# A change to a kernel

A Trainium2 kernel in Tile. Each change is traced through the code before it is run; then its result is given, and at the end why.

## The inputs

From the reference program:

~~~python
D_MODEL = 2048
BATCH = 1
SEQ = 256
DEPTH = 2
HEAD_DIM = 128
ROT_DIM = HEAD_DIM // 4
ROPE_THETA = 500000.0
NORM_EPS = 1e-6
D_FF = 4 * D_MODEL
D_PLE = 256
N_A_LAYERS = DEPTH // 2
N_B_LAYERS = DEPTH - N_A_LAYERS
QBLOCK = 128
NEG_INF = -1e30
FORCE_SCORE = 1e9
TINY = 1e-20
DILATED_GROUPS = ((128, 1), (512, 4), (2048, 16))
HEADS_PER_GROUP_A = D_MODEL // (2 * HEAD_DIM)
NSA_HEADS = D_MODEL // HEAD_DIM
NSA_KV_GROUPS = 4
CMP_LEN = 32
CMP_STRIDE = 16
CMP_HIDDEN = 2 * HEAD_DIM
SLC_LEN = 64
SLC_TOP_N = 16
WIN_LEN = 512
N_NSA_BRANCH = 3
kernel_name = "yoco_dilated_nsa_hybrid"
_drawn_inputs = setup_inputs
def setup_inputs(seed: int = 0) -> dict:
    key = jax.random.key(seed)
    ks = jax.random.split(key, 24)
    f32 = jnp.float32
    def nrm(k, shape, fan_in, scale=1.0):
        return jax.random.normal(k, shape, f32) * (scale * fan_in ** -0.5)
    def gain(k, shape):
        return 1.0 + 0.02 * jax.random.normal(k, shape, f32)
    GA = len(DILATED_GROUPS)
    a_in_cols = 3 * GA * HEADS_PER_GROUP_A * HEAD_DIM
    a_out_rows = HEADS_PER_GROUP_A * HEAD_DIM
    b_q_cols = NSA_HEADS * HEAD_DIM + N_NSA_BRANCH * NSA_HEADS
    kv_cols = 6 * NSA_KV_GROUPS * HEAD_DIM
    return {
        "x": jax.random.normal(ks[0], (BATCH, SEQ, D_MODEL), f32),
        "p": jax.random.normal(ks[1], (DEPTH, BATCH, SEQ, D_PLE), f32),
        "a_w_in": nrm(ks[2], (N_A_LAYERS, D_MODEL, a_in_cols), D_MODEL),
        "a_w_out": nrm(ks[3], (N_A_LAYERS, a_out_rows, D_MODEL), a_out_rows),
        "b_w_qg": nrm(ks[4], (N_B_LAYERS, D_MODEL, b_q_cols), D_MODEL),
        "b_w_out": nrm(ks[5], (N_B_LAYERS, NSA_HEADS * HEAD_DIM, D_MODEL), NSA_HEADS * HEAD_DIM),
        "kv_norm_g": gain(ks[6], (D_MODEL,)),
        "w_kv_shared": nrm(ks[7], (D_MODEL, kv_cols), D_MODEL),
        "cmp_pe_k": 0.1 * jax.random.normal(ks[8], (CMP_LEN, HEAD_DIM), f32),
        "cmp_w1_k": nrm(ks[9], (CMP_LEN * HEAD_DIM, CMP_HIDDEN), CMP_LEN * HEAD_DIM),
        "cmp_w2_k": nrm(ks[10], (CMP_HIDDEN, HEAD_DIM), CMP_HIDDEN, 2.0),
        "cmp_pe_v": 0.1 * jax.random.normal(ks[11], (CMP_LEN, HEAD_DIM), f32),
        "cmp_w1_v": nrm(ks[12], (CMP_LEN * HEAD_DIM, CMP_HIDDEN), CMP_LEN * HEAD_DIM),
        "cmp_w2_v": nrm(ks[13], (CMP_HIDDEN, HEAD_DIM), CMP_HIDDEN, 2.0),
        "attn_norm_g": gain(ks[14], (DEPTH, D_MODEL)),
        "mlp_norm_g": gain(ks[15], (DEPTH, D_MODEL)),
        "mlp_w1": nrm(ks[16], (DEPTH, D_MODEL, D_FF), D_MODEL),
        "mlp_w2": nrm(ks[17], (DEPTH, D_FF, D_MODEL), D_FF, 0.5),
        "ple_norm_g": gain(ks[18], (DEPTH, D_MODEL)),
        "ple_w_gate": nrm(ks[19], (DEPTH, D_MODEL, D_MODEL), D_MODEL),
        "ple_w_proj": nrm(ks[20], (DEPTH, D_PLE, D_MODEL), D_PLE, 0.5),
        "final_norm_g": gain(ks[21], (D_MODEL,)),
    }
def setup_inputs(seed=0):
    import zlib
    import numpy as np
    out = dict(_drawn_inputs(seed))
    spreads = {}
    factors = {'kv_norm_g': 6.148,
     'cmp_pe_k': 4.098,
     'attn_norm_g': 6.448,
     'mlp_norm_g': 3.634,
     'ple_norm_g': 64.0,
     'final_norm_g': 7.596,
     'cmp_pe_v': 8.0}
    for name, (base, spread) in spreads.items():
        noise = np.random.default_rng([zlib.crc32(name.encode()), seed]).standard_normal(out[name].shape)
        drawn = base * np.exp(spread * noise) if base else spread * noise
        out[name] = __import__('jax').numpy.asarray(drawn.astype(out[name].dtype))
    for name, factor in factors.items():
        out[name] = (out[name] * factor).astype(out[name].dtype)
    return out
~~~

## The kernel

This version passes the check below. Parts that the changes do not touch are left out, as marked.

~~~python
import math
from contextlib import ExitStack
import numpy as np
import concourse.bass as bass
import concourse.tile as tile
from concourse import mybir
from concourse._compat import with_exitstack
F32 = mybir.dt.float32
F32R = mybir.dt.float32r
AF = mybir.ActivationFunctionType
ALU = mybir.AluOpType
P = 128
D = 2048
T = 256
KT = D // P
DH = 128
EPS = 1e-6
SCALE = DH ** -0.5
NEG = -1e30
TINY = 1e-20
HA = 8
NGA = 3
HB = 16
GB = 4
NFB = 4
CH = 1024
ROPE_SWAP = [(j + 16) % 32 for j in range(32)]
WARM_UP = 9
UNIT_AHEAD = (0, 1, 2, 4, 5)
DMA_AHEAD = 7
SPLIT_AHEAD = 3
RAW_BUFS, HI_BUFS, LO_BUFS = 4, 6, 5
G_ATTN, G_MLP, G_PLE, G_KV, G_FIN = 0, 2, 4, 6, 7
def f32(ap):
    return ap.bitcast(F32)
def halved(ap):
    return ap.rearrange("p (h a s) -> p a h s", h=2, s=2)
def plain(ap):
    return ap.rearrange("p (a h s) -> p a h s", h=2, s=2)
class Program:
    def __init__(self):
        self.steps, self.active, self.waiting, self.after = [], [], [], []
    def op(self, fn):
        self.steps.append((None, fn))
    def chunk(self, src, fn):
        self.steps.append((src, fn))
    def collect(self, fn):
        kept, self.steps = self.steps, []
        fn()
        got, self.steps = self.steps, kept
        return got
    def advance(self):
        started, self.waiting = self.waiting, []
        going = []
        for g in self.active + started:
            try:
                (self.after if next(g) == "tensor" else going).append(g)
            except StopIteration:
                pass
        self.active = going
    def finish_tensor(self):
        after, self.after = self.after, []
        for g in after:
            self.begin(g)
    def until(self, cond):
        for _ in range(100):
            if cond():
                return
            self.advance()
            self.finish_tensor()
        raise RuntimeError("a step waits for what no earlier step makes")
    def begin(self, g):
        try:
            next(g)
            self.active.append(g)
        except StopIteration:
            pass
    def run(self, load, copy, sub):
        srcs = [s for s, _ in self.steps if s is not None]
        raw, hi, lo = {}, {}, {}
        loaded = at = copied = subbed = 0
        for src, fn in self.steps:
            if src is None:
                g = fn()
                if g is not None:
# ... lines 86 to 90 left out
            ahead = max(0, min(SPLIT_AHEAD, at - KT // 2 + 2))
            while loaded < len(srcs) and loaded <= at + DMA_AHEAD:
                if loaded >= RAW_BUFS and loaded - RAW_BUFS >= subbed:
                    break
                raw[loaded] = load(loaded, srcs[loaded])
                loaded += 1
            while copied < loaded and copied <= at + ahead + (ahead > 0):
                hi[copied] = copy(copied, raw[copied])
                copied += 1
            while subbed < copied and subbed <= at + ahead:
                lo[subbed] = sub(subbed, raw.pop(subbed), hi[subbed])
                subbed += 1
            if not starting:
                self.advance()
            self.waiting += fn(hi.pop(at), lo.pop(at)) or []
            self.finish_tensor()
            at += 1
        self.until(lambda: not self.active and not self.waiting)
@with_exitstack
def kernel_body(ctx: ExitStack, tc: tile.TileContext, a: dict, out: bass.AP):
    nc = tc.nc
    ctx.enter_context(tc.manual_schedule())
    prog = Program()
    const = ctx.enter_context(tc.tile_pool(name="const", bufs=1))
    xpool = ctx.enter_context(tc.tile_pool(name="x", bufs=1))
    stat = ctx.enter_context(tc.tile_pool(name="stat", bufs=2))
    tmp = ctx.enter_context(tc.tile_pool(name="tmp", bufs=2))
    xap = ctx.enter_context(tc.tile_pool(name="xa", bufs=KT))
    wpool = ctx.enter_context(tc.tile_pool(name="w", bufs=4))
    pspool = ctx.enter_context(tc.tile_pool(name="ps", bufs=1, space=bass.MemoryType.PSUM))
    cur = {}
    def open_pool(key):
        es = ExitStack()
        cur[key] = es.enter_context(tc.tile_pool(name=key, reuse_waits="tile", bufs=1))
        cur[key + "/es"] = es
    def close_pool(key):
        cur.pop(key)
        cur.pop(key + "/es").close()
    def bank():
        return pspool.tile([P, 512], F32, tag="mm", name="mm", bufs=4)
    def banks2():
        return pspool.tile([P, 2, 512], F32, tag="at", name="at", bufs=2)
    gains = const.tile([P, 8, KT], F32, name="gains")
    xg0 = xpool.tile([P, 2 * T + KT], F32, name="x0")
    nc.scalar.dma_start(xg0, a["xg0"])
    xp = [xg0[:, :2 * T]] + [xpool.tile([P, 2 * T], F32, name=f"x{j}") for j in range(1, KT // 2)]
    x = [xp[k // 2][:, k % 2 * T:(k % 2 + 1) * T] for k in range(KT)]
    ones = const.tile([P, P], F32, name="ones")
    nc.vector.memset(ones, 1.0)
    ident = const.tile([P, P], F32, name="ident")
    ropeC = const.tile([32, T], F32, name="ropeC")
    ropeS = const.tile([32, T], F32, name="ropeS")
    pair = const.tile([P, 64], F32, name="pair")
    warm = const.tile([P, 1], F32, name="warm")
    nc.scalar.copy(warm, ones[:, :1])
    def gain(gi, k):
        return xg0[:, 2 * T + k:2 * T + k + 1] if gi == G_ATTN else gains[:, gi, k:k + 1]
    def load_x(j, order="xTA"):
        nc.sync.dma_start(xp[j], a[order][:, j * 2 * T:(j + 1) * 2 * T])
    def load(n, src):
        t = wpool.tile([P, CH], F32, tag="raw", name="raw", bufs=RAW_BUFS)
        for c in pieces(n) if n == 0 else [slice(0, CH)]:
            nc.sync.dma_start(t[:, c], src[:, c])
        if n < KT // 2 - 1:
            load_x(n + 1)
        return t
    def pieces(n):
        return [slice(0, CH // 2), slice(CH // 2, CH)] if n < 2 else [slice(0, CH)]
    def copy(n, t):
        hi = wpool.tile([P, CH], F32R, tag="hi", name="whi", bufs=HI_BUFS)
        for i, c in enumerate(pieces(n)):
            nc.scalar.copy(hi[:, c], t[:, c])
            if n == i == 0:
                early.append(split_hi(1, G_ATTN))
        return hi
    def sub(n, t, hi):
        lo = wpool.tile([P, CH], F32R, tag="lo", name="wlo", bufs=LO_BUFS)
        for i, c in enumerate(pieces(n)):
            nc.vector.tensor_sub(lo[:, c], t[:, c], f32(hi)[:, c])
            if n == i == 0:
                split_lo(early[0], 1, G_ATTN)
                x_a0[1] = early[0]
        return lo
    early = []
    class Norm:
        def __init__(self):
            self.acc, self.n, self.done, self.r = None, 0, 0, None
        def square(self, k, eng=None):
            s = stat.tile([P, T], F32, tag="acc", name="acc") if self.n == 0 else \
                tmp.tile([P, T], F32, tag="sq", name="sq", bufs=3)
            if self.n == 0:
                self.acc = s
            if eng is None:
                nc.scalar.activation(s, x[k], AF.Square)
            else:
                eng.tensor_mul(s, x[k], x[k])
            self.n += 1
            return s
        def add(self, s, eng=None):
            if s is not self.acc:
                (eng or nc.vector).tensor_add(self.acc, self.acc, s)
            self.done += 1
        def column(self, parts, ps=None):
            if ps is None:
                ps = banks2()[:, 0, :] if parity[0] else bank()
            for j in range(2):
                for i, p in enumerate(parts):
                    nc.tensor.matmul(ps[:, j:j + 1], p[:, j * P:(j + 1) * P], ones[:, :1],
                                     start=i == 0, stop=i == len(parts) - 1)
            return ps
        def root(self, ps):
            self.v, self.z = (stat.tile([P, 2], F32, tag=n, name=n, bufs=1) for n in ("sv", "sz"))
            nc.vector.tensor_scalar(self.v, ps[:, :2], 1.0 / D, EPS, op0=ALU.mult, op1=ALU.add)
            nc.scalar.activation(self.z, self.v, AF.Sqrt)
        def invert(self, diag=True):
            v, z = self.v, self.z
            y, r = (stat.tile([P, 2], F32, tag=n, name=n, bufs=b) for n, b in (("sy", 1), ("col", 2)))
            nc.vector.reciprocal(y, z)
            nc.vector.tensor_mul(z, y, y)
            nc.vector.scalar_tensor_tensor(z, z, -0.5, v, op0=ALU.mult, op1=ALU.mult)
            nc.vector.scalar_tensor_tensor(r, z, 1.5, y, op0=ALU.add, op1=ALU.mult)
            self.col = r
            if diag:
                self.diag = stat.tile([P, T], F32, tag="diag", name="diag", bufs=1)
                for j in range(2):
                    nc.vector.tensor_scalar_mul(self.diag[:, j * P:(j + 1) * P], ident, r[:, j:j + 1])
        def spread(self, ps):
            nc.tensor.matmul(ps[:, 128:128 + T], ones, self.diag, start=True, stop=True)
            return ps[:, 128:128 + T]
        def factor(self, roped=False):
            while self.done < KT:
                yield
            yield "tensor"
            ps = self.column([self.acc])
            yield
            self.root(ps)
            yield
            self.invert()
            yield "tensor"
            rp = self.spread(ps)
            yield
            r = stat.tile([P, T], F32, tag="sr", name="sr", bufs=1)
            nc.scalar.copy(r, rp)
            if roped:
                yield
                self.rc = stat.tile([P, T], F32, tag="rc", name="rc", bufs=1)
                self.rs = stat.tile([32, T], F32, tag="rs", name="rs", bufs=1)
                nc.vector.tensor_mul(self.rs, r[:32, :], ropeS)
                nc.vector.tensor_copy(self.rc, r)
                nc.vector.tensor_mul(self.rc[:32, :], r[:32, :], ropeC)
            self.r = r
        @property
        def rb(self):
            return self.r
    def split_hi(k, gi, eng=None):
        t = xap.tile([P, 2 * T], F32R, tag="xa", name="xa")
        if eng is None:
            nc.scalar.activation(t[:, :T], x[k], AF.Identity, scale=gain(gi, k))
        else:
            eng.tensor_scalar_mul(t[:, :T], x[k], gain(gi, k))
        return t
    def split_lo(t, k, gi):
        nc.vector.scalar_tensor_tensor(t[:, T:], x[k], gain(gi, k), f32(t[:, :T]),
                                       op0=ALU.mult, op1=ALU.subtract)
    def split_x(k, gi, to, eng=None):
        t = split_hi(k, gi, eng)
        yield
        split_lo(t, k, gi)
        to[k] = t
    def renorm(k, gi, to, norm):
        t = split_hi(k, gi)
        s = norm.square(k)
        yield
        split_lo(t, k, gi)
        to[k] = t
        norm.add(s)
    def have(acts, k):
        prog.until(lambda: acts[k] is not None)
        return acts[k]
    def mm_tiles(hi, lo, tiles, run=1):
        for n in range(0, len(tiles), run):
            for ps, col, rhs, first, last in tiles[n:n + run]:
                nc.tensor.matmul(ps, hi[:, col:col + P], rhs, start=first, stop=False)
            for ps, col, rhs, first, last in tiles[n:n + run]:
                nc.tensor.matmul(ps[:, :T], lo[:, col:col + P], rhs[:, :T], start=False, stop=last)
    def sum_halves(ps):
        s = tmp.tile([P, T], F32, tag="es", name="es", bufs=4)
        nc.scalar.copy(s, ps[:, :T])
        t = tmp.tile([P, T], F32, tag="et", name="et", bufs=7)
        nc.vector.tensor_add(t, ps[:, T:], s)
        return t
    parity = [0]
    def four_banks():
        parity[0] ^= 1
        if parity[0]:
            return [bank() for _ in range(4)]
        return [p[:, i, :] for p in (banks2(), banks2()) for i in range(2)]
    def delayed(g, n):
        for _ in range(n):
            yield
        yield from g
    def quad(src, nk, acts, done, hooks=None, single_ring=False, late=False, twos=()):
        st = []
        for c in range(nk // 2):
            def step(hi, lo, c=c):
                if c == 0:
                    st.extend([bank() for _ in range(4)] if single_ring else four_banks())
                for i in range(2):
                    have(acts, 2 * c + i)
                mm_tiles(hi, lo, [(st[f], i * 512 + f * P, acts[2 * c + i], 2 * c + i == 0, 2 * c + i == nk - 1)
                                  for f in range(4) for i in range(2)], 2 if c in twos else 1)
                if c < nk // 2 - 1:
                    return []
                return [delayed(done(f, st[f]), f // 2 if late else 0) for f in range(4)]
            prog.chunk(src(c), step)
            for fn in (hooks or {}).get(c, ()):
                prog.op(fn)
    def single(src, acts, done, mid=(), ring=bank, twos=()):
        st = []
        for c in range(2):
            def step(hi, lo, c=c):
                if c == 0:
                    st.append(ring())
                tiles = []
                for i in range(8):
                    k = 8 * c + i
                    tiles.append((st[0], i * P, have(acts, k), k == 0, k == KT - 1))
                mm_tiles(hi, lo, tiles, 2 if c in twos else 1)
                return [done(st[0])] if c else []
            prog.chunk(src(c), step)
            if c == 0:
                for fn in mid:
                    prog.op(fn)
    def two_banks(mm):
        if mm:
            return [bank(), bank()]
        b = banks2()
        return [b[:, 0, :], b[:, 1, :]]
    def token_major(src, acts, done, hooks=None, ring=bank, whole=False, kt=KT, first=False):
        st = []
        for c in range(kt // 2):
# ... lines 332 to 355 left out
    def to_head(ps, norm, dst, roped, mark, late=0):
# ... lines 357 to 365 left out
        else:
            sh = tmp.tile([32, T], F32, tag="rsh", name="rsh", bufs=2)
# ... lines 368 to 371 left out
        mark()
    def split_to(dst, src):
        nc.scalar.copy(dst[:, :T], src)
        yield
        nc.vector.tensor_sub(dst[:, T:], src, f32(dst[:, :T]))
    def add_to_x(k, ps):
        nc.vector.tensor_add(x[k], ps[:, :T], x[k])
        nc.vector.tensor_add(x[k], ps[:, T:], x[k])
    def new_x():
        return [None] * KT
    def out_proj(src, nk, oT, gi, to, norm, hooks, single_ring, twos=()):
        for q in range(4):
            def done(f, ps, q=q):
                add_to_x(4 * q + f, ps)
                yield
                yield from renorm(4 * q + f, gi, to, norm)
            quad(lambda c, q=q: src[q * (nk // 2) + c], nk, oT, done, hooks if q == 0 else None,
                 single_ring and q == 0, True, twos if q == 0 else ())
            if q == 0 and single_ring:
                prog.op(lambda: parity.__setitem__(0, 1))
    def mlp(layer, xg, norm, to, norm2):
        def down(b, q, ps0, ps1, mm):
            c = slice(q * 512, (q + 1) * 512)
            if b == q == 0:
                cur["y"] = cur["h"].tile([P, 2, D], F32, name=f"y{layer}")
# ... lines 397 to 423 left out
        for b in range(NFB):
            h = [None] * 16
            for q in range(4):
                def done(f, ps, q=q, h=h):
                    t = sum_halves(ps)
                    yield
                    while norm.r is None:
                        yield
                    nc.vector.scalar_tensor_tensor(t, t, 0.0, norm.rb, op0=ALU.max, op1=ALU.mult)
                    yield
                    nc.scalar.activation(t, t, AF.Square)
                    ht = cur["h"].tile([P, 2 * T], F32R, tag="h", name="h", bufs=20)
                    yield from split_to(ht, t)
                    h[4 * q + f] = ht
# ... lines 438 to 445 left out
    def load_p(layer, to):
        for k in range(2):
            s = cur["h"].tile([P, T], F32, tag="ps", name="ps", bufs=2)
            nc.gpsimd.dma_start(s, a["pT"][layer][:, k * T:(k + 1) * T])
            t = cur["h"].tile([P, 2 * T], F32R, tag="pg", name="pg", bufs=2)
            yield
            yield from split_to(t, s)
            to[k] = t
    def ple(layer, pg, xg, norm, nxt, norm2, last):
        pj = [None] * KT
        gain_row = {}
        def load_gain():
            gain_row["row"] = f32(cur["h"].tile([P, 2 * T], F32R, tag="h", name="h", bufs=20))
            nc.sync.dma_start(gain_row["row"], a["g_last"])
        def last_quad(pt):
            kept, ps, xt = [], {}, {}
            keep = lambda: f32(cur["h"].tile([P, 2 * T], F32R, tag="h", name="h", bufs=20))
            halves = [slice(0, T), slice(T, 2 * T)]
            col = {}
            def row(j, k):
                hi, lo = kept[k // 2]
                xk, c = have(xg, k), slice(k % 2 * 512, k % 2 * 512 + 512)
                xh, xl = xk[:, j * P:(j + 1) * P], xk[:, T + j * P:T + (j + 1) * P]
                nc.tensor.matmul(ps[j], xh, hi[:, c], start=k == 0, stop=False)
                nc.tensor.matmul(ps[j], xl, hi[:, c], start=False, stop=False)
                nc.tensor.matmul(ps[j], xh, lo[:, c], start=False, stop=k == KT - 1)
            def turn(j, q, to):
                for f in range(4):
                    nc.tensor.transpose(to[:, f * P:(f + 1) * P], x[4 * q + f][:, j * P:(j + 1) * P], ident)
                return to
            def sums():
                prog.until(lambda: norm2.done == KT - 4)
                col["ps"] = banks2()
                norm2.column([norm2.acc], col["ps"][:, 1, :])
                for n in ("sv", "sz", "sy", "col"):
                    col[n] = stat.tile([P, 2], F32, tag=n, name=n, bufs=2 if n == "col" else 1)
                both = stat.tile([P, 4], F32, tag="sw", name="sw", bufs=1)
                col["sw"], col["ss"] = both[:, :2], both[:, 2:]
                nc.vector.tensor_scalar(col["sw"], col["ps"][:, 1, :2], 1.0 / D, EPS, op0=ALU.mult, op1=ALU.add)
            def gate(j):
                sg, xn = keep(), keep()
                s, w = col["ss"][:, j:j + 1], col["sw"][:, j:j + 1]
                for c in halves:
                    nc.scalar.activation(sg[:, c], ps[j][:, c], AF.Sigmoid, scale=norm.col[:, j:j + 1])
                nc.scalar.activation(warm, ones[:, :1], AF.Sqrt)
                for c in halves:
                    nc.vector.tensor_mul(xn[:, c], sg[:, c], pt[j][:, c])
                    nc.vector.tensor_add(xn[:, c], xn[:, c], xt[j][:, c])
                nc.scalar.activation(sg, xn, AF.Square, accum_out=s)
                nc.scalar.activation(col["sz"][:, j:j + 1], s, AF.Sqrt, scale=1.0 / D, bias=w)
                return xn
            def factor(j):
                s, w, v, z, y, r = (col[n][:, j:j + 1] for n in ("ss", "sw", "sv", "sz", "sy", "col"))
                nc.vector.scalar_tensor_tensor(v, s, 1.0 / D, w, op0=ALU.mult, op1=ALU.add)
                nc.vector.reciprocal(y, z)
                nc.vector.tensor_mul(z, y, y)
                nc.vector.scalar_tensor_tensor(z, z, -0.5, v, op0=ALU.mult, op1=ALU.mult)
                nc.vector.scalar_tensor_tensor(r, z, 1.5, y, op0=ALU.add, op1=ALU.mult)
                return r
            def by_feature(n, rb):
                q, i = divmod(n, 2)
                if i == 0:
                    outs[q] = keep()
                o, src = outs[q], xp[n].rearrange("p (f t) -> p f t", f=2)[:, :, :P]
                nc.vector.tensor_mul(o[:, halves[i]].rearrange("p (f t) -> p f t", f=2), src,
                                     rb[:, None, :].to_broadcast([P, 2, P]))
                if i:
                    nc.sync.dma_start(out[:, q * 512:(q + 1) * 512], o)
            def finish():
                xt[0] = turn(0, 3, xt[0])
                xn = gate(0)
                r = factor(0)
                diag = stat.tile([P, T], F32, tag="diag", name="diag", bufs=1)[:, :P]
# ... lines 519 to 525 left out
                nc.vector.scalar_tensor_tensor(o, xn, r, gain_row["row"], op0=ALU.mult, op1=ALU.mult)
                nc.sync.dma_start(out[:, 3 * 512:D], o)
                for n in range(5):
                    by_feature(n, rb)
# ... lines 530 to 536 left out
                for q, c0, c1, eng in ((0, 0, 256, nc.vector), (1, 0, 256, nc.scalar), (0, 256, 512, nc.vector),
# ... lines 538 to 551 left out
                    else:
                        nc.vector.tensor_scalar_mul(o[:, c0:c1], turned[q][:, c0:c1], r)
                    nc.sync.dma_start(dst, o[:, c0:c1])
            outs = {}
            for c in range(KT // 2):
# ... lines 557 to 571 left out
        def gate_done(k, ps):
# ... lines 573 to 583 left out
            yield
            if last or k < 12:
                s = norm2.square(k)
                if last:
# ... lines 588 to 590 left out
            else:
                yield from renorm(k, G_KV, nxt, norm2)
        for q in range(4):
            def proj_done(f, ps, q=q):
                s = tmp.tile([P, T], F32, tag="es", name="es", bufs=4)
                nc.scalar.copy(s, ps[:, :T])
                t = cur["h"].tile([P, T], F32, tag="pj", name="pj", bufs=8)
                nc.vector.tensor_add(t, ps[:, T:], s)
                pj[4 * q + f] = t
                return
                yield
            if q == 3 and last:
                pt = {}
                def pt_done(j, ps):
                    pt[j] = f32(cur["h"].tile([P, 2 * T], F32R, tag="h", name="h", bufs=20))
                    nc.scalar.copy(pt[j], ps)
                    return
                    yield
                parity[0] ^= 1
                token_major(lambda c: a["w_proj"][layer * 4 + q], pg, pt_done,
                            ring=bank if parity[0] else banks2, kt=2)
                last_quad(pt)
                return
            if q == 2 and last:
                prog.op(load_gain)
            quad(lambda c, q=q: a["w_proj"][layer * 4 + q], 2, pg, proj_done, twos=() if q else (0,))
            hooks = {4: [norm.factor]} if q == 0 else {}
            if q == 3 and not last:
                for c in range(6):
                    hooks[c] = [lambda k=k: split_x(k, G_KV, nxt) for k in (2 * c, 2 * c + 1)]
# ... lines 621 to 624 left out
    def start0():
        ps = bank()
        for _ in range(WARM_UP):
            nc.tensor.matmul(ps[:, :P], ones, ones, start=True, stop=True)
        open_pool("A")
        pa = cur["A"]
        cur["mA"] = pa.tile([P, 2, 2 * T], F32, name="mA")
    def tables():
        nc.sync.dma_start(gains, a["gains"])
        nc.sync.dma_start(ident, a["ident"])
        nc.sync.dma_start(ropeC, a["ropeCA"])
        nc.sync.dma_start(ropeS, a["ropeSA"])
        nc.sync.dma_start(cur["mA"].rearrange("p j t -> p (j t)"), a["mA"])
    prog.op(start0)
    def start_x(k):
        return split_x(k, G_ATTN, x_a0)
    prog.op(lambda: split_x(0, G_ATTN, x_a0, nc.vector))
    def square_pair(j):
        pa = cur["A"]
        if j == 0:
            cur["sum2"] = pa.tile([P, 2, 2 * T], F32, name="p", tag="p")[:, 0]
        total = cur["sum2"]
        s = f32(pa.tile([P, 2 * T], F32R, tag="oT", name="oT", bufs=HA)) if j else total
        nc.scalar.activation(s, xp[j], AF.Square)
        yield
        if j:
            nc.vector.tensor_add(total, total, s)
        if j == KT // 2 - 1:
            n_a0.acc = stat.tile([P, T], F32, tag="acc", name="acc")
            nc.vector.tensor_add(n_a0.acc, total[:, :T], total[:, T:])
            n_a0.done = KT
    qk, va, ready = {}, {}, {}
    oT = [None] * HA
    def qk_done(h, i, ps):
        if i == 0:
            qk[h] = cur["A"].tile([P, 6 * T], F32, tag="qk", name="qk", bufs=2)
            ready[h] = 0
        def mark():
            ready[h] += 1
        yield from to_head(ps, n_a0, qk[h][:, i * T:(i + 1) * T], True, mark)
    def v_done(u, j, ps):
        while n_a0.r is None:
            yield
        if j == 0:
            va[u] = cur["A"].tile([P, 2, 512], F32, tag="v12", name="v12", bufs=2) if u % 3 else \
                cur["A"].tile([P, 2, 2, 512], F32R, tag="v0", name="v0", bufs=2)
            ready["v", u] = 0
        v, col = va[u], n_a0.col[:, j:j + 1]
        nc.scalar.activation(v[:, j] if u % 3 else v[:, j, 0], ps, AF.Identity, scale=col)
        if not u % 3:
            yield
            nc.vector.scalar_tensor_tensor(v[:, j, 1], ps, col, f32(v[:, j, 0]), op0=ALU.mult, op1=ALU.subtract)
        ready["v", u] += 1
    sm = {}
    def a_scores(h):
        prog.until(lambda: ready.get(h) == 6)
        sb = banks2()
        for j in range(2):
            own = slice(j * P, (j + 1) * P)
            for g in (1, 2, 0):
                q, k = qk[h][:, g * T:(g + 1) * T], qk[h][:, (3 + g) * T:(4 + g) * T]
                nc.tensor.matmul(sb[:, j, T + (g - 1) * P:T + g * P] if g else sb[:, j, :T], q[:, own],
                                 k[:, own] if g else k, start=True, stop=True)
        yield
        pa = cur["A"]
        p = pa.tile([P, 2, 2 * T], F32, tag="p", name="p")
        s4 = pa.tile([P, 4], F32, tag="s4", name="s4", bufs=2)
        for j in range(2):
            nc.vector.tensor_tensor_reduce(out=p[:, j], in0=sb[:, j], in1=cur["mA"][:, j], scale=-SCALE, scalar=3e38,
                                           op0=ALU.add, op1=ALU.min, accum_out=s4[:, j:j + 1])
        yield
        for j in range(2):
            nc.scalar.activation(p[:, j], p[:, j], AF.Exp, bias=s4[:, j:j + 1], scale=-1.0,
                                 accum_out=s4[:, 2 + j:3 + j])
        yield
        nc.vector.reciprocal(s4[:, 2:4], s4[:, 2:4])
        for j in range(2):
            nc.vector.tensor_scalar_mul(p[:, j], p[:, j], s4[:, 2 + j:3 + j])
        sm[h] = p
    def a_transpose(h):
        prog.until(lambda: h in sm)
        p = sm.pop(h)
        tr = banks2()
        for i in range(4):
            for j in range(2):
                nc.tensor.transpose(tr[:, i // 2, (i % 2 * 2 + j) * P:(i % 2 * 2 + j + 1) * P],
                                    p[:, j, i * P:(i + 1) * P], ident)
        yield
        pt = cur["A"].tile([P, 2, 2, T], F32R, tag="pt", name="pt", bufs=2)
        pl = cur["A"].tile([P, 2 * T], F32, tag="pl", name="pl", bufs=2)
        early = tr[:, 0].rearrange("p (b t) -> p b t", b=2)
        nc.scalar.copy(pt[:, :, 0, :], early)
        nc.scalar.copy(pl, tr[:, 1])
        yield
        nc.vector.tensor_sub(pt[:, :, 1, :], early, f32(pt[:, :, 0, :]))
        sm[h, "T"] = pt, pl
    def a_pv(h, wide=False):
        u0, u1 = h // 4 * 3, h // 4 * 3 + 1 + h % 4 // 2
        prog.until(lambda: (h, "T") in sm and ready.get(("v", u0)) == ready.get(("v", u1)) == 2)
        pt, pl = sm.pop((h, "T"))
        pv = (banks2()[:, 0, :] if wide else bank())[:, :T]
        c = slice(h % 4 * P, (h % 4 + 1) * P)
        def far(j):
            for vp, pp in ((0, 0), (0, 1), (1, 0)):
                nc.tensor.matmul(pv, va[u0][:, j, vp, c], pt[:, j, pp, :], start=j == vp == pp == 0,
                                 stop=j == vp == 1)
        far(0)
        for g in range(2):
            n = slice((h % 2 * 2 + g) * P, (h % 2 * 2 + g + 1) * P)
            for j in range(2):
                nc.tensor.matmul(pv[:, j * P:(j + 1) * P], va[u1][:, j, n], pl[:, g * T + j * P:g * T + (j + 1) * P],
                                 start=False, stop=False)
        far(1)
        yield
        o = cur["A"].tile([P, 2 * T], F32R, tag="oT", name="oT", bufs=HA)
        nc.scalar.copy(plain(o[:, :T]), halved(pv))
        yield
        nc.vector.tensor_sub(plain(o[:, T:]), halved(pv), plain(f32(o[:, :T])))
        oT[h] = o
    def v_unit(u, hooks=None, ring=bank, first=False):
        token_major(lambda c: a["w_v"][u * 8 + c], x_a0, lambda j, ps: v_done(u, j, ps), hooks, ring, first=first)
    hooks = {c: [lambda k=k: start_x(k) for k in (2 * c + 2, 2 * c + 3)] for c in range(7)}
    hooks[4].append(tables)
    v_unit(0, hooks, banks2, True)
    prog.op(lambda: nc.vector.tensor_add(pair, ident[:, :64], ident[:, 64:]) and None)
    for h in range(HA):
        for i in range(6):
            single(lambda c, h=h, i=i: a["w_qk"][(h * 6 + i) * 2 + c], x_a0,
                   lambda ps, h=h, i=i: qk_done(h, i, ps), mid=
                   [lambda h=h: a_scores(h - 1)] if h and i == 1 else
                   [lambda h=h: a_transpose(h - 1)] if h and i == 3 else
                   [lambda i=i: square_pair(2 * i)] if not h and i < 4 else (),
                   twos=(0,) if i == 0 and h in UNIT_AHEAD or i == 5 and 0 < h < HA - 1 else
                   (1,) if h and i == 1 else ())
            if not h and i < 4:
                prog.op(lambda i=i: square_pair(2 * i + 1))
            if not h and i == 3:
                prog.op(lambda: n_a0.factor(True))
            if 0 < h < HA - 1 and i == 4:
                prog.op(lambda h=h: a_pv(h - 1))
            if h in (2, 3) and i < 4:
                prog.op(lambda j=4 * h - 8 + i: load_x(j, order="xT"))
        u = (1, 2, None, 3, 4, None, None, 5)[h]
        if h == HA - 1:
            v_unit(5, {2: [lambda: a_scores(HA - 1)], 6: [lambda: a_transpose(HA - 1)],
                       7: []})
        elif u:
            v_unit(u)
    out_proj(a["w_oA"], HA, oT, G_MLP, x_m0, n_m0,
             {0: [lambda: a_pv(HA - 2, True)], 1: [lambda: a_pv(HA - 1, True)]}, True, (0, 2))
    prog.op(lambda: close_pool("A"))
    prog.op(lambda: open_pool("h"))
    def plain_rope():
        nc.sync.dma_start(ropeC, a["ropeC"])
        nc.sync.dma_start(ropeS, a["ropeS"])
    prog.op(plain_rope)
    p0, p1 = [None] * 2, [None] * 2
# ... lines 782 to 785 left out
    def start1():
        while x_kv[KT - 1] is None or n_b1.r is None:
            yield
        close_pool("h")
        open_pool("O")
        kvt["o0"] = cur["O"].tile([P, 2 * T], F32R, tag="ob", name="ob", bufs=HB // 2)
# ... lines 792 to 796 left out
        kvt["vc"] = pb.tile([P, GB * DH], F32R, name="vc")
        nc.gpsimd.memset(f32(kvt["vc"]), 0.0)
        kvt["m0"] = pb.tile([P, P], F32, name="m0")
        kvt["m1"] = pb.tile([P, T], F32, name="m1")
        kvt["mc"] = pb.tile([P, 2, 2, 16], F32, name="mc")
# ... lines 802 to 804 left out
        kvt["gs"] = pb.tile([P, 2, 64], F32, name="gs")
        for j in range(2):
            kvt["pc", j] = pb.tile([P, P], F32R, name=f"pc{j}")
            kvt["pcT", j] = pb.tile([P, T], F32R, name=f"pcT{j}")
            for n in ("pc", "pcT"):
                nc.gpsimd.memset(f32(kvt[n, j]), 0.0)
        for n in ("w2_k", "w2_v"):
            zt[n] = pb.tile([P, 2, DH], F32, name=n)
            nc.gpsimd.dma_start(zt[n], a[n])
        for n in ("rcC", "rcS"):
            zt[n] = pb.tile([64, 32], F32, name=n)
# ... lines 816 to 818 left out
        for n in ("rk", "rv"):
            zt[n] = pc.tile([P, GB * T], F32, name=n)
        for j in range(2):
            zt["z", j] = pc.tile([P, 8, 2, GB, 16], F32R, name=f"z{j}")
            nc.gpsimd.memset(f32(zt["z", j]), 0.0)
        for n in ("pe_k", "pe_v"):
            zt[n] = pc.tile([P, 32], F32, name=n)
            nc.gpsimd.dma_start(zt[n], a[n])
    KW = 16 + 2 * T
    def k_tile():
        return cur["O"].tile([P, 2 * KW + 32], F32R, tag="ko", name="ko", bufs=GB)
    def o_tile(h):
        if h == 0:
            return kvt["o0"]
        if h < HB // 2:
            return cur["O"].tile([P, 2 * T], F32R, tag="ob", name="ob", bufs=HB // 2)
        if h >= HB - 4:
            return xap.tile([P, 2 * T], F32R, tag="xa", name="xa")
        g, at = ((0, 0), (0, 2 * T), (1, 2 * T - 64), (2, 2 * T - 128))[h - HB // 2]
        if h != HB // 2 + 1:
            pairs[g] = k_tile()
        return pairs[g][:, at:at + 2 * T]
    def kt(g, part):
        return kvt["k", g][:, part * KW:(part + 1) * KW]
    def kt_blocks(g, part, i):
        return kt(g, part)[:, 16:].rearrange("p (j n t) -> p j n t", j=2, n=2)[:, :, i, :]
    def raw_quad(n, i, hooks=None):
        def done(f, ps):
            def mark():
                ready[n] = ready.get(n, 0) + 1
            yield from to_head(ps, n_b1, lambda: zt[n][:, f * T:(f + 1) * T], False, mark, f)
        quad(lambda c: a["w_kv"][i * 8 + c], KT, x_kv, done, hooks)
    def key_quad(n, i, which, hooks=None, twos=()):
        def done(f, ps):
            t = tmp.tile([P, T], F32, tag="et", name="et", bufs=7)
            yield from to_head(ps, n_b1, t, True, lambda: None, 2 * f)
            t2 = t.rearrange("p (j t) -> p j t", j=2)
            yield
            nc.scalar.copy(kt_blocks(f, 0, which), t2)
            yield
            nc.vector.tensor_sub(kt_blocks(f, 1, which), t2, f32(kt_blocks(f, 0, which)))
            ready[n] = ready.get(n, 0) + 1
        quad(lambda c: a["w_kv"][i * 8 + c], KT, x_kv, done, hooks, twos=twos)
    def value_unit(n, i, hooks=None):
        def done(j, ps):
            col = n_b1.col[:, j:j + 1]
            if (n, 0) not in kvt:
                value_tiles(n, cur["S"])
            if j:
                nc.scalar.activation(kvt[n, 1], ps, AF.Identity, scale=col)
            else:
                v = kvt[n, 0]
                nc.scalar.activation(v[:, 0], ps, AF.Identity, scale=col)
                yield
                nc.vector.scalar_tensor_tensor(v[:, 1], ps, col, f32(v[:, 0]), op0=ALU.mult, op1=ALU.subtract)
            ready[n, j] = True
        token_major(lambda c: a["w_kv"][i * 8 + c], x_kv, done, hooks, banks2)
    def z_group(n, b):
        prog.until(lambda: ready.get("r" + n) == GB)
        raw, pe, z = zt["r" + n], zt["pe_" + n], zt["z", b % 2]
        zf = cur["C"].tile([P, GB, 15, 8], F32, tag="zf", name="zf", bufs=2)
        part = list(raw.ap[0])
        win = bass.AP(tensor=raw.tensor, offset=raw.offset + 8 * b, ap=[part, [T, GB], [16, 15], [1, 8]])
        for g in range(GB):
            nc.vector.tensor_add(zf[:, g], win[:, g],
# ... lines 884 to 886 left out
        for g in range(GB):
            nc.scalar.copy(h4[:, g], zf[:, g])
        yield
        for g in range(GB):
            nc.vector.tensor_sub(l4[:, g], zf[:, g], f32(h4[:, g]))
        ready["z", n, b] = True
    def compress(n, ring, then):
        st = []
        for c in range(8):
            def step(hi, lo, c=c):
                b = c // 2
                prog.until(lambda: ("z", n, b) in ready)
                z = zt["z", b % 2]
                if c == 0:
                    st.append(ring()[:, :256])
                for i in range(4):
                    zl = z[:, 4 * (c % 2) + i].rearrange("p a g n -> p (a g n)")
                    cols = slice(i * 256, (i + 1) * 256)
                    nc.tensor.matmul(st[0], zl, hi[:, cols], start=c == 0 and i == 0, stop=False)
                    nc.tensor.matmul(st[0], zl, lo[:, cols], start=False, stop=c == 7 and i == 3)
                return [gelu(n, st[0])] if c == 7 else []
            prog.chunk(a["w_c1"][(0 if n == "k" else 8) + c], step)
# ... lines 909 to 912 left out
    def gelu(n, ps):
        s = tmp.tile([P, T], F32, tag="et", name="et", bufs=7)
        nc.scalar.copy(s, ps)
        yield
        if n == "k":
# ... lines 918 to 922 left out
        t = tmp.tile([64, T], F32, tag="et", name="et", bufs=7)
        u = tmp.tile([64, T], F32, tag="et", name="et", bufs=7)
# ... lines 925 to 936 left out
        ps = bank()
# ... lines 938 to 940 left out
        if n == "k":
            uT = cur["B"].tile([P, P], F32, name="uT", tag="uT", bufs=1)
            nc.scalar.copy(uT, ps[:, :P])
        else:
            uT = cur["B"].tile([P, 8, 3, 16], F32, name="uT3")
            nc.scalar.copy(uT, ps[:, :P].rearrange("p (b n) -> p b n", n=16)[:, :, None, :]
                           .to_broadcast([P, 8, 3, 16]))
        yield
        yield "tensor"
        yield from (comp_k(uT) if n == "k" else comp_v(uT))
    def comp_k(uT):
        ps = bank()
# ... lines 953 to 956 left out
        kc = cur["B"].tile([64, DH], F32, name="kc")
        nc.scalar.mul(kc, ps[:64, :DH], 0.5)
        yield
        w = cur["B"].tile([64, 32], F32, name="kcr")
# ... lines 961 to 967 left out
        ps = bank()
# ... lines 969 to 976 left out
    def comp_v(uT):
        ps = bank()
        for g in range(GB):
            for k in range(2):
                nc.tensor.matmul(ps[:48, g * DH:(g + 1) * DH], uT[:, 4 * k + g].rearrange("p a n -> p (a n)"),
                                 zt["w2_v"][:, k, :], start=k == 0, stop=k == 1)
        yield
        v = kvt["vc"]
        nc.scalar.mul(v[:48], ps[:48, :], 0.5)
        yield
        nc.vector.scalar_tensor_tensor(v[32:48], ps[32:48, :], 0.5, f32(v[32:48]), op0=ALU.mult, op1=ALU.subtract)
        ready["vc"] = True
    def zipped(one, two):
        for i in range(max(len(one), len(two))):
            prog.steps += one[i] if i < len(one) else []
            prog.steps += two[i] if i < len(two) else []
    def by_chunk(steps):
        out = []
        for s in steps:
            if s[0] is not None:
                out.append([])
            out[-1].append(s)
        return out
    def both(f, g):
        zipped(by_chunk(prog.collect(f)), by_chunk(prog.collect(g)))
# ... lines 1002 to 1009 left out
    def value_tiles(n, pool):
        kvt[n, 0] = pool.tile([P, 2, GB * DH], F32R, name=n + "0")
        kvt[n, 1] = pool.tile([P, GB * DH], F32, name=n + "1")
    def start_heads():
        close_pool("C")
        open_pool("S")
    prog.op(start_heads)
    def pt_tile():
        return cur["S"].tile([P, 6 * T], F32R, tag="pt", name="pt", bufs=1)
    def q_tile():
        return cur["S"].tile([P, 2 * T], F32R, tag="qT", name="qT", bufs=1)
# ... lines 1021 to 1055 left out
    def q_done(h, ps):
        t = sum_halves(ps)
        sh = tmp.tile([32, T], F32, tag="rsh", name="rsh", bufs=2)
        nc.vector.stream_shuffle(sh, t[:32, :], ROPE_SWAP)
        nc.vector.tensor_mul(t, t, n_b1.rc)
        nc.vector.tensor_mul(sh, sh, n_b1.rs)
        nc.vector.tensor_add(t[:32, :], t[:32, :], sh)
        yield
        d = q_tile()
        nc.scalar.copy(d[:, :T], t)
        nc.vector.tensor_sub(d[:, T:], t, f32(d[:, :T]))
        qT[h] = d
    def b_scores(h, ring=bank):
# ... lines 1069 to 1083 left out
        ps = cur["S"]
        p = ps.tile([P, 3 * T], F32, tag="p", name="p", bufs=2)
        nm = ps.tile([P, 6], F32, tag="nm", name="nm", bufs=3)
        sums = ps.tile([P, 3, 2], F32, tag="sums", name="sums", bufs=3)
        ce = ps.tile([P, 32], F32, tag="ce", name="ce", bufs=3)
# ... lines 1089 to 1097 left out
        for i, dst, src, mask in parts:
# ... lines 1099 to 1102 left out
        for i, dst, src, mask in parts:
# ... lines 1104 to 1122 left out
    def b_transpose(h):
# ... lines 1124 to 1127 left out
        for i, src in enumerate((p[:, :P], p[:, T:T + P], p[:, P:T], p[:, 2 * T:2 * T + P],
                                 p[:, T + P:2 * T], p[:, 2 * T + P:], f32(pc))):
            nc.tensor.transpose(tr[:, i * P:(i + 1) * P], src, ident)
        yield
        pt = pt_tile()[:, :4 * T].rearrange("p (b a t) -> p b a t", b=2, a=2)
        pl = cur["S"].tile([P, T], F32, tag="pl", name="pl", bufs=1)
# ... lines 1134 to 1146 left out
        pt, pl = sm.pop(("bT", h))
        pv = (banks2()[:, 0, :] if wide else bank())[:, :T]
# ... lines 1149 to 1173 left out
        prog.op(lambda key=key: close_pool(key))
# ... lines 1175 to 1180 left out
def _quads(w):
    k, n = w.shape
    return w.reshape(k // 256, 2, P, n // 512, 512).transpose(3, 0, 2, 1, 4).reshape(-1, P, CH)
def _singles(w):
    n = w.shape[1] // P
    return w.reshape(2, 8, P, n, P).transpose(3, 0, 2, 1, 4).reshape(-1, P, CH)
def _feature_major(v):
    k = v.shape[1]
    return v.T.reshape(k // P, P, -1).transpose(1, 0, 2).reshape(P, -1)
def _order():
    return np.arange(T).reshape(T // 4, 2, 2).transpose(1, 0, 2).ravel()
def _tables():
# ... lines 1193 to 1195 left out
    def cs(pos):
        ang = pos.astype(f)[:, None] * inv[None, :]
        c, s = np.cos(ang).astype(f), np.sin(ang).astype(f)
        return np.concatenate([c, c], 1), np.concatenate([-s, s], 1)
# ... lines 1200 to 1204 left out
    c, s = cs(np.tile(cmp_pos, GB))
# ... lines 1206 to 1251 left out
def kernel(**inputs):
# ... lines 1253 to 1259 left out
    args = {n: nc.dram_tensor(f"in_{n}", v.shape, _mybir.dt.from_np(v.dtype), kind="ExternalInput").ap()
            for n, v in laid.items()}
    out = nc.dram_tensor("out_0", (P, T // P * D), F32, kind="ExternalOutput").ap()
# ... lines 1263 to 1269 left out
~~~

## The check

Each version is built for the chip and then run in the instruction-level simulator with its race detector on. The run must end, and the outputs must be finite and agree with the reference within bounds. A version can fail by a data race, a semaphore race, a deadlock, NaN or inf, wrong values, a read of memory that it has not written, or a refusal by the build. The simulator fills memory that was never written with NaN and refuses most reads of bytes that still belong to an earlier tile. Tile gives a tile its slot at its first write; tiles of one tag take their slots in the order in which the code first writes them, while other ready work may be reordered; a deadlock over slots is found when the kernel is built.

## Change 1, to the kernel above

~~~diff
--- before.py
+++ after.py
@@ -117,6 +117,7 @@
     tmp = ctx.enter_context(tc.tile_pool(name="tmp", bufs=2))
     xap = ctx.enter_context(tc.tile_pool(name="xa", bufs=KT))
     wpool = ctx.enter_context(tc.tile_pool(name="w", bufs=4))
+    dpool = ctx.enter_context(tc.tile_pool(name="bounce", bufs=1, space=bass.MemoryType.DRAM))
     pspool = ctx.enter_context(tc.tile_pool(name="ps", bufs=1, space=bass.MemoryType.PSUM))
     cur = {}
     def open_pool(key):
@@ -128,6 +129,14 @@
         cur.pop(key + "/es").close()
     def bank():
         return pspool.tile([P, 512], F32, tag="mm", name="mm", bufs=4)
+    def bounce(src, name, to):
+        m = src.shape[1] // 4
+        d = dpool.tile([P, 4 * m], F32, tag=name, name=name, bufs=2)
+        nc.sync.dma_start(d, src)
+        yield
+        d4 = d.rearrange("(a s) (b n) -> b s a n", a=4, b=4)
+        for b in range(4):
+            nc.sync.dma_start(to[32 * b:32 * b + 32], d4[b])
     def banks2():
         return pspool.tile([P, 2, 512], F32, tag="at", name="at", bufs=2)
     gains = const.tile([P, 8, KT], F32, name="gains")
@@ -700,7 +709,28 @@
         nc.vector.reciprocal(s4[:, 2:4], s4[:, 2:4])
         for j in range(2):
             nc.vector.tensor_scalar_mul(p[:, j], p[:, j], s4[:, 2 + j:3 + j])
-        sm[h] = p
+        if h == HA - 1:
+            sm[h] = p
+            return
+        yield from a_turn(h, p)
+    def a_turn(h, p):
+        pa = cur["A"]
+        z = pa.tile([P, 4 * T], F32, tag="z", name="zA", bufs=1)
+        nc.vector.transpose(z.rearrange("p (b i j r) -> p j i b r", b=4, i=4, j=2), p.rearrange("p j (i b s) -> p j i b s", i=4, b=4))
+        yield
+        w = pa.tile([P, 4, T], F32, tag="w", name="wA", bufs=1)
+        yield from bounce(z, "dA", w)
+        yield
+        yield
+        pt = pa.tile([P, 2, 2, T], F32R, tag="pt", name="pt", bufs=1)
+        w5 = w.rearrange("p a (i j r) -> p i j a r", i=4, j=2)
+        pt6 = pt.rearrange("p i l (j a r) -> p l i j a r", j=2, a=4)
+        for i in range(2):
+            nc.scalar.copy(pt6[:, 0, i], w5[:, i])
+        yield
+        for i in range(2):
+            nc.vector.tensor_sub(pt6[:, 1, i], w5[:, i], f32(pt6[:, 0, i]))
+        sm[h, "T"] = pt, [[w5[:, 2 + g, j] for j in range(2)] for g in range(2)]
     def a_transpose(h):
         prog.until(lambda: h in sm)
         p = sm.pop(h)
@@ -710,14 +740,14 @@
                 nc.tensor.transpose(tr[:, i // 2, (i % 2 * 2 + j) * P:(i % 2 * 2 + j + 1) * P],
                                     p[:, j, i * P:(i + 1) * P], ident)
         yield
-        pt = cur["A"].tile([P, 2, 2, T], F32R, tag="pt", name="pt", bufs=2)
-        pl = cur["A"].tile([P, 2 * T], F32, tag="pl", name="pl", bufs=2)
+        pt = cur["A"].tile([P, 2, 2, T], F32R, tag="pt", name="pt", bufs=1)
+        pl = cur["A"].tile([P, 4, T], F32, tag="w", name="wA", bufs=1).rearrange("p a t -> p (a t)")[:, :2 * T]
         early = tr[:, 0].rearrange("p (b t) -> p b t", b=2)
         nc.scalar.copy(pt[:, :, 0, :], early)
         nc.scalar.copy(pl, tr[:, 1])
         yield
         nc.vector.tensor_sub(pt[:, :, 1, :], early, f32(pt[:, :, 0, :]))
-        sm[h, "T"] = pt, pl
+        sm[h, "T"] = pt, [[pl[:, g * T + j * P:g * T + (j + 1) * P] for j in range(2)] for g in range(2)]
     def a_pv(h, wide=False):
         u0, u1 = h // 4 * 3, h // 4 * 3 + 1 + h % 4 // 2
         prog.until(lambda: (h, "T") in sm and ready.get(("v", u0)) == ready.get(("v", u1)) == 2)
@@ -732,7 +762,7 @@
         for g in range(2):
             n = slice((h % 2 * 2 + g) * P, (h % 2 * 2 + g + 1) * P)
             for j in range(2):
-                nc.tensor.matmul(pv[:, j * P:(j + 1) * P], va[u1][:, j, n], pl[:, g * T + j * P:g * T + (j + 1) * P],
+                nc.tensor.matmul(pv[:, j * P:(j + 1) * P], va[u1][:, j, n], pl[g][j],
                                  start=False, stop=False)
         far(1)
         yield
@@ -752,16 +782,13 @@
             single(lambda c, h=h, i=i: a["w_qk"][(h * 6 + i) * 2 + c], x_a0,
                    lambda ps, h=h, i=i: qk_done(h, i, ps), mid=
                    [lambda h=h: a_scores(h - 1)] if h and i == 1 else
-                   [lambda h=h: a_transpose(h - 1)] if h and i == 3 else
+                   [lambda h=h: a_pv(h - 1)] if 0 < h < HA - 1 and i == 5 else
                    [lambda i=i: square_pair(2 * i)] if not h and i < 4 else (),
-                   twos=(0,) if i == 0 and h in UNIT_AHEAD or i == 5 and 0 < h < HA - 1 else
-                   (1,) if h and i == 1 else ())
+                   twos=(0,) if i == 0 and h in UNIT_AHEAD else (1,) if h and i == 1 or 0 < h < HA - 1 and i == 5 else ())
             if not h and i < 4:
                 prog.op(lambda i=i: square_pair(2 * i + 1))
             if not h and i == 3:
                 prog.op(lambda: n_a0.factor(True))
-            if 0 < h < HA - 1 and i == 4:
-                prog.op(lambda h=h: a_pv(h - 1))
             if h in (2, 3) and i < 4:
                 prog.op(lambda j=4 * h - 8 + i: load_x(j, order="xT"))
         u = (1, 2, None, 3, 4, None, None, 5)[h]
~~~

### Trace

1. The hunks in order.
 - Hunk 1 adds `dpool`, a DRAM pool named "bounce".
 - Hunk 2 adds `bounce(src, name, to)`: one DMA from SBUF into a DRAM tile (tag `dA`, `bufs=2`), a yield, then four DMAs back, all on `nc.sync`.
 - Hunk 3 ends `a_scores` with `a_turn` for heads 0 to 6. `a_turn` uses tags `z` (1 slot, [P,1024] F32), `w` (1 slot, [P,4,256] F32) and `pt` (now 1 slot).
 - Hunk 4 keeps `a_transpose` for head 7, with `pt` at `bufs=1` and `pl` taken from tag `w`, 1 slot.
 - Hunk 5 makes `a_pv` read `pl[g][j]`.
 - Hunk 6 drops the `a_transpose(h - 1)` mid hook at i == 3, moves `a_pv(h - 1)` from after i == 4 into the middle of i == 5, and shifts `twos`.

2. Is the index map of the block transpose right? The Trainium skill's VectorE page says that the DVE transposes independent 32×32 blocks. The input block (j,i,b) on partitions 32a..32a+31 holds query 128j+32a+r and key 32b+s of part i. The output is z[32a+s, b, i, j, r] = p[32a+r, j, i, b, s]. The row of z is b·256 + i·64 + j·32 + r, which matches `(b i j r)`. Each pattern has at most four free dims: 2, 4, 4, 32. The map is consistent.

3. Does the bounce put each block on the right partitions? `m` = 1024/4 = 256. `d4[b]` has shape [32 s, 4 a, 256 n] and goes to `to[32 * b:32 * b + 32]`. So w[32b+s, a, (i j r)] = p[32a+r, j, i, b, s], which is key 32b+s on the partition. For b=0 the partitions are 0..31, and for b=3 they are 96..127. All 128 partitions of `w` are written before any read. The DRAM offsets are s·1024 + a·32768 + b·256 + n, with maximum 31·1024 + 3·32768 + 3·256 + 255 = 131071. That is the last element of 128·1024, so nothing is out of bounds.

4. Does `pt` get the old layout? `pt6[:, 0, i]` is part l=0, block i, column j·128 + a·32 + r, which equals the query position. The removed path put block i, tile j at `(i % 2 * 2 + j) * P` and copied it to `pt[:, :, 0, :]`, so it is the same. The low half subtracts the F32 view of the high half from `w5[:, i]`, so it is also the same.

5. Does the matmul take `pl[g][j]`? For heads 0 to 6 it is `w5[:, 2 + g, j]`, [P,4,32] with steps 256 and 1, as moving data for 128 output columns. The element order (a, r) is the query order. The operand is SBUF F32 with partitions in dim 0 and 128 elements against 128. The Trainium skill does not say whether a builder compares ranks, so no finding rests on that.

6. Are the DRAM round trips ordered? The skill says that two DMAs on one queue are not ordered by the queue, so a wait on the first one's semaphore is needed. `d` is a pool tile written by `nc.sync.dma_start(d, src)` and read by `nc.sync.dma_start(to[...], d4[b])`. Tile tracks that read-after-write and emits the wait. The four destinations are disjoint.

7. Does the space still fit in pool "A"? Per partition, the added bytes are `z` 4096 and `w` 4096. The removed bytes are one `pt` slot, 2·2·256·4 = 4096, and two `pl` slots, 2·2048 = 4096. The net growth is 0.

8. Is one slot of `pt` and `w` enough in the ordinary heads? During head h=1, `a_scores(0)` is the mid of i=1. Its generator then writes `z`, `w` and `pt` over the next chunks. `a_pv(0)` is the mid of i=5 and pulls the generator on with `prog.until(lambda: (h, "T") in sm ...)`. The next writer is `a_turn(1)`, begun at h=2, i=1, after `a_pv(0)`. For h=4 the same holds: `a_pv(3)` at i=5, then `a_scores(4)` at h=5, i=1. For h=6, `a_pv(5)` is issued at i=5. Through head 5, each slot's last reader stands before its next first write.

9. What happens to head 6? At h=7, i=1, `a_scores(6)` runs and `a_turn(6)` fills the single slots of `pt` and `w`. The condition `0 < h < HA - 1 and i == 5` is false for h=7, so no `a_pv(6)` is issued there. It is issued only by `out_proj(... {0: [lambda: a_pv(HA - 2, True)] ...`, after chunk 0 of the output projection.

10. What does the code write between those two points? `v_unit(5, {2: [lambda: a_scores(HA - 1)], 6: [lambda: a_transpose(HA - 1)], 7: []})`. `a_transpose(7)` issues its PE transposes, yields, then takes `pt` (`bufs=1`) and `w` (`bufs=1`) and writes them with `nc.scalar.copy(pt[:, :, 0, :], early)` and `nc.scalar.copy(pl, tr[:, 1])`. The lines of `run` that start an op's generator are left out, and so is the body of `token_major`, so two cases are tested, taking the hook keys as chunk numbers.
 - Started at once: the copies come at `self.advance()` before chunk 7.
 - Put on the waiting list: the transposes come at chunk 7's advance and the copies at the advance before chunk 0 of `out_proj`.
 Hook 0 of `out_proj` comes after its chunk 0, so both cases write head 7's `pt` before the matmuls of `a_pv(6)` that read head 6's `pt`.

11. Could the ScalarE copy merely wait while the PE runs on to `a_pv(6)`? The weight splits are ahead: `copied <= at + ahead + (ahead > 0)` puts the high parts four chunks ahead, so chunk 7 and chunk 0 have theirs. `a_pv(6)` needs more. u0 = 6//4·3 = 3 and u1 = 3 + 1 + (6%4)//2 = 5, so it reads `va[5]`. That tile is written by `nc.scalar.activation(v[:, j] ...)` in `v_done(5)`, which can start only after chunk 7 of `v_unit(5)`. `advance` walks `self.active + started`, so even in the later case the active `a_transpose(7)` comes before the newly started `v_done`.

12. The cycle is therefore: ScalarE stops at head 7's `pt` copy, which needs head 6's slot. The slot is freed by the PE matmuls of `a_pv(6)`. Those need `va[5]`. `va[5]` is a ScalarE activation standing behind the stopped copy. Under `tc.manual_schedule()` the written order appears to be the engine's order. The skill gives ScalarE as a strict FIFO, so nothing overtakes on the chip.

13. Is a second edge present? `out_proj` chunk 0 takes `[bank() for _ in range(4)]` of a ring of four. `v_unit(5)` uses the default ring `bank`, and its banks are freed by the same `v_done` activations. Chunk 0 thus also waits behind ScalarE, and `a_pv(6)` is behind chunk 0 on the PE. Before the change, `pt` and `pl` had two slots each, so heads 6 and 7 could both be live.

14. Other places. `z` has one writer per head and is read by one DMA before the next head. `sm[7] = p` is kept for `a_transpose(7)`, and the `return` before `yield from` leaves it intact. The moved `a_pv` at i=5 still waits for `ready` of both value units.

15. Weighing. The index map, the coverage, the DRAM bounds and the space all close. The fault is two live heads in one slot of `pt` and one of `w`, with the release behind an instruction of the blocked engine. It is met at build time on the written order. The doubt left is whether the scheduler could lift `v_done` over the blocked copy. The forecast is a slot deadlock.

Verdict before the run: it deadlocks (chance of passing: 14 in 100).

### Result

The version deadlocked.

~~~text
DeadlockException: Deadlock detected!
Tile pt_4062 (needed by I-4064, InstTensorCopy from kernel.py::746) is waiting for a slot of tag 'pt' (without tag= or offset=, a tile's tag is its name) of pool 'A' (bufs=1); all of that tag's slots are held by pt_3814.
Tile raw_4154 (needed by I-4155, InstDMACopy from kernel.py::162) is waiting for a slot of tag 'raw' (without tag= or offset=, a tile's tag is its name) of pool 'w' (bufs=4); all of that tag's slots are held by raw_4029, raw_4056, raw_4078, raw_4119.
Tile mm_4090 (needed by I-4100, InstMatmult from kernel.py::282) is waiting for a slot of tag 'mm' (without tag= or offset=, a tile's tag is its name) of pool 'ps' (bufs=4); all of that tag's slots are held by mm_3904, mm_3905, mm_4088, mm_4089.
If the tiles on a line above must be live at the same time, raise bufs= for their tag or give some of them another tag.
  line 1290, in kernel: with _tile.TileContext(nc) as tc:
~~~

## Trying a fix

Steps 9 to 12 found this fault: `pt_4062`, needed by the copy I-4064 at line 746, is head 7's tile in `a_transpose`, and `pt_3814`, which holds the one slot, is head 6's. The `mm_4090` line is the edge of step 13; `raw_4154` waits behind them.

~~~diff
--- before.py
+++ after.py
@@ -741,6 +741,6 @@
                                     p[:, j, i * P:(i + 1) * P], ident)
         yield
-        pt = cur["A"].tile([P, 2, 2, T], F32R, tag="pt", name="pt", bufs=1)
-        pl = cur["A"].tile([P, 4, T], F32, tag="w", name="wA", bufs=1).rearrange("p a t -> p (a t)")[:, :2 * T]
+        pt = cur["A"].tile([P, 2, 2, T], F32R, tag="z", name="ptz", bufs=1)
+        pl = cur["A"].tile([P, 2 * T], F32, tag="qk", name="plq", bufs=2)
         early = tr[:, 0].rearrange("p (b t) -> p b t", b=2)
         nc.scalar.copy(pt[:, :, 0, :], early)
~~~

Head 7's `pt` takes the 4096-byte slot of `z`, last read by head 6's bounce DMA. Its `pl`, 2048 bytes, takes the `qk` slot of head 6, last read by `a_scores(6)`. Neither release needs `a_pv(6)`, and no tag grows, so the space total stays. The remaining risk is a value or race fault in the untested bounce path, or a refusal of mixed dtypes in a tag; both look less likely than a pass. Chance of passing: 82 in 100.

The patched version passed the check.

The pass confirms that the cycle over head 7's two tiles is gone, that the values agree and that the simulator finds no race; the patched version was not run on a chip. The patch cures the fault and keeps the bounce for heads 0 to 6. Head 7's copies now wait for head 6's bounce DMA and `a_scores(6)`. The move of `pl` was not tested alone. A second slot for `pt` and `w` would be another place, at 8192 more bytes per partition; it was not run, and whether pool "A" has that space was not tested.

## Why change 1 failed

A one-slot tag can be rewritten only after its old tile's last reader, and under a manual schedule that reader must not need work queued behind the new write on the blocked engine. The message shows the rule for `pt`, and the printed hook order gives the rest. Before the change, `bufs=2` for `pt` and `pl` let the last two heads be live together.

On a chip. The build stops while the instructions are being ordered, so no program exists and nothing reaches a chip.

The trace in hindsight. The forecast was right, and steps 9 to 12 decided it. Step 13 is borne out: the message shows two `mm` slots held by older tiles and the third bank of the new four waiting. Steps 10 and 13 leaned on the left-out parts of `run` and `token_major`. Step 12's "appears to be the engine's order" was a guess, and the result settles step 15's doubt: `v_done` was not lifted over the copy. The second one-slot conflict, on `w`, is not reported. The patched version does not have it, since `pl` moves to `qk`.

To carry over. When a change takes slots from a tag under a manual schedule, find for the last loop trips too where the last reader of the tile that holds the reused slot is issued, and whether that reader needs work queued behind the new tile's first write.
